# A change to a kernel

A Trainium2 kernel in raw Bass. Each change is traced through the code before it is run; then its result is given, and at the end why.

## The inputs

From the reference program:

~~~python
D_MODEL = 1024
BATCH = 1
SEQ = 512
DEPTH = 1
N_MIXERS = 4
N_SSD_LAYERS = (DEPTH + N_MIXERS - 1) // N_MIXERS
N_GLA_LAYERS = (DEPTH + N_MIXERS - 2) // N_MIXERS
N_RWKV_LAYERS = (DEPTH + N_MIXERS - 3) // N_MIXERS
N_S5_LAYERS = (DEPTH + N_MIXERS - 4) // N_MIXERS
DEEPNORM_ALPHA = (2 * DEPTH) ** 0.25
DEEPNORM_BETA = (8 * DEPTH) ** -0.25
LN_EPS = 1e-5
RMS_EPS = 1e-5
SSD_D_INNER = 2 * D_MODEL
SSD_HEAD_DIM = 64
SSD_N_HEADS = SSD_D_INNER // SSD_HEAD_DIM
SSD_N_GROUPS = 4
SSD_D_STATE = 128
SSD_CONV = 4
SSD_CHUNK = 64
SSD_CONV_DIM = SSD_D_INNER + 2 * SSD_N_GROUPS * SSD_D_STATE
SSD_IN_DIM = SSD_D_INNER + SSD_CONV_DIM + SSD_N_HEADS
GLA_N_HEADS = 4
GLA_D_K = D_MODEL // 2
GLA_D_V = D_MODEL
GLA_GATE_RANK = 16
GLA_TAU = 16.0
GLA_CHUNK = 64
GLA_IN_DIM = 2 * GLA_D_K + 2 * GLA_D_V + GLA_GATE_RANK
RWKV_HEAD_DIM = 64
RWKV_N_HEADS = D_MODEL // RWKV_HEAD_DIM
RWKV_DECAY_LORA = 64
RWKV_A_LORA = 64
RWKV_GATE_LORA = 160
RWKV_GN_EPS = 64e-5
TOP_K = 2
~~~

The reference program's inputs, by name, type and shape:

~~~text
x: float32 [1, 512, 1024]
c: float32 [1, 1024]
ada_w: float32 [1, 1024, 6144]
ada_b: float32 [1, 6144]
ln1_g: float32 [1, 1024]
ln1_b: float32 [1, 1024]
ln2_g: float32 [1, 1024]
ln2_b: float32 [1, 1024]
ssd_w_in: float32 [1, 1024, 5152]
ssd_conv_w: float32 [1, 4, 3072]
ssd_conv_b: float32 [1, 3072]
ssd_dt_bias: float32 [1, 32]
ssd_a_log: float32 [1, 32]
ssd_d: float32 [1, 32]
ssd_norm_g: float32 [1, 2048]
ssd_w_out: float32 [1, 2048, 1024]
gla_w_in: float32 [0, 1024, 3088]
gla_w_gate: float32 [0, 16, 512]
gla_b_gate: float32 [0, 512]
gla_norm_g: float32 [0, 1024]
gla_w_out: float32 [0, 1024, 1024]
rwkv_mu: float32 [0, 6, 1024]
rwkv_w_in: float32 [0, 3, 1024, 1024]
rwkv_w0: float32 [0, 1024]
rwkv_w_w1: float32 [0, 1024, 64]
rwkv_w_w2: float32 [0, 64, 1024]
rwkv_a0: float32 [0, 1024]
rwkv_w_a1: float32 [0, 1024, 64]
rwkv_w_a2: float32 [0, 64, 1024]
rwkv_w_g1: float32 [0, 1024, 160]
rwkv_w_g2: float32 [0, 160, 1024]
rwkv_k_k: float32 [0, 1024]
rwkv_k_a: float32 [0, 1024]
rwkv_r_k: float32 [0, 16, 64]
rwkv_gn_g: float32 [0, 1024]
rwkv_gn_b: float32 [0, 1024]
rwkv_w_out: float32 [0, 1024, 1024]
s5_w_in: float32 [0, 1024, 1024]
s5_a_re: float32 [0, 64, 64]
s5_a_im: float32 [0, 64, 64]
s5_log_dt: float32 [0, 64]
s5_b_re: float32 [0, 64, 64, 16]
s5_b_im: float32 [0, 64, 64, 16]
s5_c_re: float32 [0, 64, 16, 64]
s5_c_im: float32 [0, 64, 16, 64]
s5_d: float32 [0, 1024]
s5_w_glu: float32 [0, 1024, 2048]
s5_w_out: float32 [0, 1024, 1024]
moe_w_up: float32 [1, 16, 1024, 2048]
moe_w_down: float32 [1, 16, 1024, 1024]
router_w: float32 [1024, 16]
router_b: float32 [16]
~~~

## The kernel

This version passes the check below. Parts that the changes do not touch are left out, as marked.

~~~python
from contextlib import ExitStack
import numpy as np
import concourse.bass as bass
from concourse import mybir
F32 = mybir.dt.float32
F32R = mybir.dt.float32r
I32 = mybir.dt.int32
ALU = mybir.AluOpType
ACT = mybir.ActivationFunctionType
AX = mybir.AxisListType
ds = bass.ds
P = 128
D = 1024
T = 512
DC = D // P
TT = T // P
# ... lines 17 to 23 left out
XBC = 2
NT = XBC + GW // P
ZT = GW // P
COL_X, COL_B, COL_C, COL_DT = DI, 2 * DI, 2 * DI + G * NS, 2 * DI + 2 * G * NS
E = 16
# ... lines 29 to 32 left out
MU = DC + DC // 2
CONSTS = 16
RING = 4
AHEAD = 8
ROWS = 2 * T
BLOCKS = ROUNDS * E
def build(nc, x, c, ada_w, ada_b, ln1_g, ln1_b, ln2_g, ln2_b, w_in, conv_w, conv_b, dt_bias, a_log,
          d_skip, norm_g, w_out, w_up, w_down, router_w, router_b, out):
    ctx = ExitStack()
    with ctx:
# ... lines 43 to 59 left out
        before = place(P)
# ... lines 61 to 78 left out
        oacc = place(TT * D).rearrange("p (t n) -> p t n", t=TT)
# ... lines 80 to 86 left out
        both = place
# ... lines 88 to 97 left out
        raw = place(2 * DC * D).rearrange("p (i n) -> p i n", i=DC)
# ... lines 99 to 103 left out
        ysplit = place(2 * 4 * T).rearrange("p (s k t) -> p s k t", s=2, k=4)
# ... lines 105 to 107 left out
        stage = place(2 * D).rearrange("p (u n) -> p u n", u=2)
# ... lines 109 to 129 left out
        rstd4 = place(TT)
# ... lines 131 to 153 left out
        rows = place(2 * P, m_at + 256).rearrange("p (s n) -> p s n", s=2)
# ... lines 155 to 166 left out
        ring = place(RING * 2 * D).rearrange("p (u n) -> p u n", u=RING)
# ... lines 168 to 173 left out
        extra = place(4 * P).rearrange("p (t s) -> p t s", t=TT)
        xfull = yblk.rearrange("p (k s) -> p k s", k=DC)
# ... lines 176 to 190 left out
        red, red2, cnt = r4(TT, 1), r4(TT, 1), r4(1)
        cum = r4(TT + 1).rearrange("p (t e) -> p t e", e=E)
        place = space(half, "moe_r", 21200, F32R)
# ... lines 194 to 200 stand in the diff
        place = space(half, "moe_i", 2 * (BLOCKS + 2) + 2, I32)
        idx = place(2 * (BLOCKS + 2)).rearrange("p (b c) -> p b c", c=2)
        gix = place(1)
        six = place(1)
        half.close()
        ps = ctx.enter_context(nc.psum_tensor("ps", [P, 8, 512], F32))
        bank = lambda i: ps[:, i, :]
        bank4 = lambda i: ps[:, i, :].rearrange("p (c t) -> p c t", c=4)
# ... lines 209 to 215 left out
        s_uh, s_ul, s_unit = sems("s_uh s_ul s_unit")
# ... lines 217 to 222 left out
        s_out, s_oacc, s_adau, s_bc, s_bcu, s_accz = sems("s_out s_oacc s_adau s_bc s_bcu s_accz")
        s_adap, s_modt, s_rwp, s_rws, s_rwc, s_wo, s_prex, s_xfa, s_xfd, s_diag = sems("s_adap s_modt s_rwp s_rws s_rwc s_wo s_prex s_xfa s_xfd s_diag")
        s_n, s_fold, s_var1, s_sd1, s_shift, s_nrm, s_sum, s_lasth, s_lastl, s_row, s_done = sems("s_n s_fold s_var1 s_sd1 s_shift s_nrm s_sum s_lasth s_lastl s_row s_done")
        ld_zero, s_first, s_h2f, s_x1p, s_xg0, s_tokt = sems("ld_zero s_first s_h2f s_x1p s_xg0 s_tokt")
        s_h2t, s_h2tc, s_lg, s_mx, s_ex, s_mask, s_pos, s_nblk = sems("s_h2t s_h2tc s_lg s_mx s_ex s_mask s_pos s_nblk")
        s_wh, s_wl, s_wu = sems("s_wh s_wl s_wu")
        s_tab, s_tabc, s_sel, s_idxp, s_idx, s_gix, s_six, s_ready = sems("s_tab s_tabc s_sel s_idxp s_idx s_gix s_six s_ready")
        s_gate0, ld_h2, ld_g, ld_sc = sems("s_gate0 ld_h2 ld_g ld_sc")
        s_xgt, s_xeh, s_xel, s_gate, s_hid, s_hp, s_hTh, s_hTl, s_ye = sems("s_xgt s_xeh s_xel s_gate s_hid s_hp s_hTh s_hTl s_ye")
        ld_adaA = [sem(f"ld_adaA{i}") for i in range(DC)]
        ld_ada = [sem(f"ld_ada{i}") for i in range(2)]
        ld_u = [sem(f"ld_u{i}") for i in range(2)]
        ld_y = [sem(f"ld_y{i}") for i in range(TT)]
        ld_w = [sem(f"ld_w{i}") for i in range(RING)]
        ld_raw = [sem(f"ld_raw{i}") for i in range(2)]
        x_bank = lambda k: 1 + k % 6
# ... lines 239 to 244 stand in the diff
        ctx.enter_context(nc.allow_non_contiguous_dma("columns of a few constants"))
        block = ctx.enter_context(nc.Block())
        def groups(run, body, last):
            with run.Fori(0, G - 1) as g:
                body(g)
            last(G - 1)
        ZU, XU, OU = ZT, NT, 4
        TU = ZU + XU + OU
# ... lines 253 to 255 left out
        def unit_x(g, i):
            return i if isinstance(g, int) and g == 0 else TU * g + (i - TU + XU + ZU)
        def unit_o(g, q, last):
# ... lines 259 to 264 stand in the diff
        def _(sp):
            sp.dma_start(ccol, c.rearrange("a (p k) -> p (a k)", k=DC)).then_inc(ld_c, 16)
            adaA_v = ada_w.rearrange("l (p k) n -> p (l k) n", k=DC)
            for k in range(DC):
# ... lines 269 to 272 left out
                if k == DC - 3:
                    for t in range(TT):
                        sp.dma_start(oacc[:, t, :], x[0, t * P:(t + 1) * P, :]).then_inc(ld_x, 16)
            w_v = w_in.rearrange("l (k p) n -> p (l k) n", p=P)
            def load_tile(u, slot, col):
                if not (isinstance(u, int) and u < 2):
                    sp.wait_ge(s_ul, u - 1)
                sp.dma_start(stage[:, slot, :].rearrange("p (k n) -> p k n", k=DC), w_v[:, :, ds(col, P)]).then_inc(ld_u[slot], 16)
# ... lines 281 to 284 left out
            wo_v = w_out.rearrange("l (g k p) n -> p (l g) k n", p=P, k=4)
            def ada_piece(g, k):
                sp.wait_ge(s_adau, DC * g + max(k, 1))
                sp.dma_start(ada[:, k % 2, :], adaA_v[:, k, ds(g * D + 2 * D, D)]).then_inc(ld_ada[k % 2], 16)
            def mod_piece(k):
# ... lines 290 to 295 left out
                sp.dma_start(pieces[k], adaA_v[:, k, ds((G - 1) * D + 2 * D, D)]).then_inc(ld_adaA[k], 16)
            def last_turn():
                g = G - 1
                load_z = lambda i: load_tile(unit_z(g, i), i % 2, g * GW + i * P)
                def load_o(q):
                    sp.wait_ge(s_ul, unit_o(g, q, True) - 1)
                    n, kk = q // 2, q % 2
                    sp.dma_start(stage[:, q % 2, :].rearrange("p (k n) -> p k n", k=2),
                                 wo_v[:, g, 2 * kk:2 * kk + 2, n * 512:(n + 1) * 512]).then_inc(ld_u[q % 2], 16)
# ... lines 305 to 307 left out
                sp.dma_start(acc[0:1, :], ada_b[0:1, ds(g * D + 2 * D, D)]).then_inc(ld_bg, 16)
# ... lines 309 to 318 left out
                sp.wait_ge(s_unit, unit_z(G - 1, ZU))
# ... lines 320 to 327 left out
            def turn(g):
                load_z = lambda i: load_tile(unit_z(g, i), i % 2, g * GW + i * P)
                load_z(0)
                load_z(1)
                sp.wait_ge(s_accz, g + 1)
                sp.dma_start(acc[0:1, :], ada_b[0:1, ds(g * D + 2 * D, D)]).then_inc(ld_bg, 16)
                ada_piece(g, 0)
                ada_piece(g, 1)
                load_z(2)
                ada_piece(g, 2)
                load_z(3)
# ... lines 339 to 346 stand in the diff
                    ada_piece(g, 2 * i + 5)
                for i in range(2, NT):
                    load_x(g + 1, i)
                for q in range(OU):
                    load_o(q)
            groups(sp, turn, lambda g: last_turn())
            up_v = w_up.rearrange("l e (k p) n -> (l e) p k n", p=P)
            dn_v = w_down.rearrange("l e (k p) n -> (l e) p k n", p=P)
            def load_up(e, i):
                sp.dma_start(ring[:, i % RING, :], up_v[ds(e, 1), :, i, :].rearrange("a p n -> p (a n)")).then_inc(ld_w[i % RING], 16)
# ... lines 357 to 378 stand in the diff
            for i in range(4, DC):
                load_raw(i)
# ... lines 381 to 401 stand in the diff
                load_down(E - 1, j)
            sp.wait_ge(s_x1p, 2 * final + 2)
            sp.wait_ge(s_xgt, 2 * final + 2)
            sp.wait_ge(s_first, 1)
            for t in range(TT):
                if t == 1:
                    sp.wait_ge(s_hp, 2 * final + 4)
                sp.dma_start(xt[:, t, :], ydram[t * P:(t + 1) * P, :]).then_inc(ld_y[t], 16)
                sp.dma_start(second[t], ydram[T + t * P:T + (t + 1) * P, :]).then_inc(ld_y[t], 16)
                if t == 1:
                    sp.wait_ge(s_wl, moe_unit(final, MU + RING - 3))
# ... lines 413 to 422 left out
        def _(pool):
# ... lines 424 to 447 left out
            def unit_low(u, slot, to=None):
                to = wsplit[:, slot] if to is None else to
                pool.wait_ge(s_uh, u + 1)
                pool.tensor_tensor(to[:, 1, :], stage[:, slot, :], to[:, 0, :].bitcast(F32), ALU.subtract).then_inc(s_ul, 1)
            pool.wait_ge(s_dth, 1)
            pool.tensor_tensor(dtsplit[1], wdt, dtsplit[0].bitcast(F32), ALU.subtract).then_inc(s_dtl, 1)
            for k in range(0, DC, 2):
                pool.wait_ge(s_hinh, k + 1)
                pool.tensor_tensor(hin[:, 1, k, :], hraw[:, k % 4, :], hin[:, 0, k, :].bitcast(F32), ALU.subtract).then_inc(s_hinl, 1)
# ... lines 457 to 470 left out
            def turn(g, last):
                heads_after = {1: (0, 1), 2: (2,), 3: (3,), 4: (4, 5), 5: (6, 7)}
                for i in range(TU - (XU if last else 0)):
                    unit_low(TU * g + (XU + i), i % 2, wlate[i - 6] if last and i >= 6 else None)
                    for h in heads_after.get(i, ()):
                        decayed_c(g, h)
                    if i == (5 if last else 7):
                        for q in (1, 2, 3):
                            pool.wait_ge(s_sq, 4 * g + q + 1)
                            if q > 1:
                                pool.wait_ge(s_sqs, 3 * g + q - 1)
                            pool.tensor_tensor(squares[0], squares[0], squares[q], ALU.add).then_inc(s_sqs, 1)
# ... lines 483 to 488 left out
            def gather(n):
                pool.wait_ge(s_idx, n + 1)
                pool.wait_ge(s_xgt, 2 * n)
                pool.tensor_copy(gix, idx[:, ds(n, 1), 0]).then_inc(s_gix, 1)
                pool.wait_ge(s_gix, n)
                pool.sem_inc(s_ready, 1)
                pool.indirect_dma_start(xg, None, h2d, bass.IndirectOffsetOnAxis(ap=gix, axis=0),
                                        bounds_check=T - 1, oob_is_err=False).then_inc(ld_g, 16)
            def select(n):
                pool.wait_ge(s_idxp, n)
                pool.tensor_copy(tabc[:, :, 0:5], tab[:, :, ds(n, 1), :].rearrange("p t a c -> p t (a c)")).then_inc(s_tabc, 1)
                pool.wait_ge(s_tabc, n + 1)
                pool.sem_inc(s_ready, 1)
# ... lines 502 to 504 left out
            def widen(n, count):
                cols = (slice(None), slice(None), ds(n * (D // E), D // E))
                row = lambda a: lnr[:, a:a + 1, ds(n * (D // E), D // E)].broadcast_to([P, TT, D // E])
                pool.tensor_tensor(x1[cols], xt[cols], row(0), ALU.mult).then_inc(s_x1p, 1)
                pool.wait_ge(s_x1p, 2 * count + 1)
                pool.tensor_tensor(x1[cols], x1[cols], row(1), ALU.add).then_inc(s_x1p, 1)
            def scatter(n, rows):
                pool.wait_ge(ld_sc, 16 * n + 16)
                pool.tensor_copy(six, idx[:, ds(n, 1), 1]).then_inc(s_six, 1)
                pool.wait_ge(s_ye, n + 2)
                pool.wait_ge(s_six, n + 1)
                pool.sem_inc(s_ready, 1)
                pool.indirect_dma_start(ydram, bass.IndirectOffsetOnAxis(ap=six, axis=0), rows, None,
                                        bounds_check=ROWS - 1, oob_is_err=False).then_inc(ld_sc, 16)
            pool.wait_ge(ld_zero, 32)
            pool.wait_ge(s_xgt, 2)
# ... lines 521 to 525 left out
            pool.wait_ge(s_fold, 4 + 1)
            widen(0, 0)
            select(3)
# ... lines 529 to 539 stand in the diff
                    op = pool.tensor_scalar((sel, extra)[e][:, t, :], iota, tokt[:, e, t:t + 1], None, ALU.is_equal)
                op.then_inc(s_sel, 1)
            pool.wait_ge(s_idxp, final + 2)
            pool.tensor_copy(tokl, idx[:, ds(final - 1, 2), 0]).then_inc(s_tokt, 1)
# ... lines 544 to 548 left out
            pool.wait_ge(s_sel, final + 3)
            pool.sem_inc(s_ready, 1)
            back_rows(0)
            back_rows(1)
            pool.wait_ge(s_x1p, 2 * final + 2)
            pool.wait_ge(ld_sc, 16 * final)
            pool.sem_inc(s_first, 1)
# ... lines 556 to 561 left out
        def _(act):
            act.sem_inc(s_e, 1)
            act.dma_start(rows[0:96, 0, :], conv_w.rearrange("a k (j p) -> (a k j) p", p=P)).then_inc(ld_small, 16)
            act.dma_start(rows[96:120, 0, :], conv_b.rearrange("a (j p) -> (a j) p", p=P)).then_inc(ld_small, 16)
            act.dma_start(rows[0:16, 1, :], norm_g.rearrange("a (j p) -> (a j) p", p=P)).then_inc(ld_small, 16)
            act.dma_start(rows[16:24, 1, :], ln1_g.rearrange("a (j p) -> (a j) p", p=P)).then_inc(ld_small, 16)
            act.dma_start(rows[24:32, 1, :], ln1_b.rearrange("a (j p) -> (a j) p", p=P)).then_inc(ld_small, 16)
# ... lines 569 to 574 left out
            def unit_high(u, slot, nth):
                act.wait_ge(ld_u[slot], 16 * nth)
                if not (isinstance(u, int) and u < 2):
                    act.wait_ge(s_unit, u - 1)
                act.activation(wsplit[:, slot, 0, :], stage[:, slot, :], ACT.Identity).then_inc(s_uh, 1)
            act.wait_ge(ld_wdt, 16)
            act.activation(dtsplit[0], wdt, ACT.Identity).then_inc(s_dth, 1)
            act.wait_ge(ld_small, 16 * 8)
            act.activation(aneg[0:32, :], aneg[0:32, :], ACT.Exp).then_inc(s_prea, 1)
            for k in range(DC):
                act.wait_ge(s_hraw, k + 1)
                act.activation(hin[:, 0, k, :], hraw[:, k % 4, :], ACT.Identity).then_inc(s_hinh, 1)
# ... lines 587 to 589 left out
            act.activation(dtv[0][0:32], ps[0:32, 3, :], ACT.Identity, bias=dtb[0:32]).then_inc(s_prea, 1)
# ... lines 591 to 604 left out
            def silu(g, i):
                act.wait_ge(s_cv, NT * g + i + 1)
                to = bT if i == 0 else cT if i == 1 else xT[:, i - XBC, :]
# ... lines 608 to 622 left out
            def turn(g, last):
# ... lines 624 to 668 left out
                if last:
                    act.wait_ge(s_abc, HG * G)
                    for i in (6, 7):
                        act.wait_ge(ld_u[i % 2], 16 * (TU // 2 * g + (XU // 2 + i // 2 + 1)))
                        act.activation(wlate[i - 6][:, 0, :], stage[:, i % 2, :], ACT.Identity).then_inc(s_uh, 1)
# ... lines 674 to 703 left out
            def half_rows(h):
# ... lines 705 to 707 left out
                act.activation(preT[h % 4], bank4(turn_bank(h)), ACT.Identity).then_inc(s_h2tc, 1)
# ... lines 709 to 711 left out
            def fold_diagonals():
# ... lines 713 to 715 left out
                for a, col in enumerate((rowa, rowb)):
                    for k in range(DC):
                        op = act.activation(diag[a][:, k, :], ident, ACT.Identity, scale=col[:, k:k + 1])
                    op.then_inc(s_diag, 1)
            def fold_copy(i):
                act.wait_ge(s_rws, 2 + i)
                n = i % 2
                act.activation(modr[:, 2 - i // 2, n * 512:(n + 1) * 512], bank(fold_bank[i]), ACT.Identity).then_inc(s_fold, 1)
            def normalise(t):
                act.wait_ge(s_shift, t + 1)
                act.wait_ge(s_h2t, TT + t + 1)
# ... lines 727 to 738 stand in the diff
            for h in range(TT + 1):
                half_rows(h)
            deviation(0)
# ... lines 742 to 751 left out
            def rows_high(n, j):
                act.wait_ge(s_xgt, 2 * n + j + 1)
                act.activation(xe[:, 0, 4 * j:4 * j + 4, :], bank4(4 + j), ACT.Identity).then_inc(s_xeh, 1)
            def hidden_high(n, j, to):
# ... lines 756 to 776 stand in the diff
                high(b, 6)
                high(b, 7)
                for i in range(DC, MU - 1):
                    high(b, i)
                gates(b)
                if not last:
                    rows_high(b + 1, 0)
                    rows_high(b + 1, 1)
                high(b, MU - 1)
                if last:
                    hidden_high(b, 0, xe)
                    hidden_high(b, 1, xe)
                for i in range(3):
                    high(b + 1, i)
# ... lines 791 to 798 left out
            act.wait_ge(s_xgt, 1)
            for k in range(4):
                op = act.activation(xfull[:, k, :], ps[:, 4, k * P:(k + 1) * P], ACT.Identity, bias=rowb[:, k:k + 1], scale=rowa[:, k:k + 1])
            op.then_inc(s_xfa, 1)
            act.wait_ge(s_fold, 4)
            act.activation(lnr, lnr, ACT.Identity, scale=ALPHA).then_inc(s_fold, 1)
# ... lines 805 to 811 stand in the diff
            act.wait_ge(s_ye, final + 1)
            act.wait_ge(s_wu, moe_unit(final + 1, 1))
            act.activation(rows2[:, 0, :], yblk, ACT.Identity).then_inc(s_lasth, 1)
# ... lines 815 to 818 left out
        def _(dve):
            for s in (s_oacc, s_var, s_stu, s_adau, s_yl, s_bcu, s_ye):
                dve.sem_inc(s, 1)
# ... lines 822 to 838 left out
            def hin_low(k):
                dve.wait_ge(s_hinh, k + 1)
                dve.tensor_tensor(hin[:, 1, k, :], hraw[:, k % 4, :], hin[:, 0, k, :].bitcast(F32), ALU.subtract).then_inc(s_hinv, 1)
# ... lines 842 to 851 left out
            def xbc_taps(g):
                dve.tensor_copy(gtaps[:, :, 0:1], taps[:, :, ds(g + 16, 1)]).then_inc(s_gtap, 1)
                dve.tensor_copy(gtaps[:, :, 1:2], taps[:, :, ds(g + 20, 1)]).then_inc(s_gtap, 1)
                dve.tensor_copy(gtaps[:, :, 2:NT], taps[:, :, ds(4 * g, 4)]).then_inc(s_gtap, 1)
# ... lines 856 to 921 left out
            def residual(n, t):
                cols = slice(n * 512, (n + 1) * 512)
                i = n * TT + t
                o, to = oacc[:, t, cols], xt[:, t, cols]
# ... lines 926 to 945 left out
            def turn(g, last):
# ... lines 947 to 986 left out
                for q in range(4):
                    dve.wait_ge(s_yh, 4 * g + q + 1)
                    dve.scalar_tensor_tensor(ysplit[:, 1, q, :], yT[:, q, :], gnd[:, 0, q:q + 1], ysplit[:, 0, q, :].bitcast(F32), ALU.mult, ALU.subtract).then_inc(s_yl, 1)
                if not last:
                    xbc_tile(g + 1, 2)
                dve.wait_ge(s_oacc, 8 * g + 1)
                dve.wait_ge(s_ms, g + 1)
                dve.tensor_scalar(rstd4, ps[:, 4, 0:TT], 1.0 / GW, EPS, ALU.mult, ALU.add).then_inc(s_var, 1)
# ... lines 995 to 997 left out
                dve.reciprocal(rstd4, rstd4).then_inc(s_rs, 1)
# ... lines 999 to 1002 left out
                if last:
                    router_weights()
                    dve.wait_ge(ld_x2, 16 * TT)
                    residual(0, 0)
                    residual(0, 1)
# ... lines 1008 to 1025 stand in the diff
            dve.wait_ge(s_prea, 2)
            dve.tensor_scalar(aneg[0:32, :], aneg[0:32, :], -1.0, None, ALU.mult).then_inc(s_dtv, 1)
            v, ev, uv, cv, lv = (a[0:32] for a in dtv)
# ... lines 1029 to 1037 left out
            step(dve.tensor_tensor(cv, ev, cv, ALU.subtract))
# ... lines 1039 to 1058 left out
            for g in range(G):
                dve.scalar_tensor_tensor(acg[32:64, g, :], stk[0:32], gmask[0:32, g:g + 1], acg[0:32, g, :].bitcast(F32), ALU.mult, ALU.subtract).then_inc(s_dtv, 1)
# ... lines 1061 to 1073 left out
            groups(dve, lambda g: turn(g, False), lambda g: turn(g, True))
# ... lines 1075 to 1078 left out
            def modulate(t):
                dve.wait_ge(s_nrm, t + 1)
                dve.wait_ge(s_fold, 4)
                link(dve.tensor_tensor(h2f[t], xt[:, t, :], modr[:, 2, :], ALU.mult))
# ... lines 1083 to 1092 stand in the diff
            residual(1, 2)
            scale(1)
            residual(1, 3)
# ... lines 1096 to 1103 left out
            dve.tensor_tensor(prob, prob, b3(red), ALU.subtract).then_inc(s_mx, 1)
# ... lines 1105 to 1157 left out
            def slots(n):
# ... lines 1159 to 1161 left out
                dve.tensor_scalar(wslot[:, ds(n, 1)], ps[:, b, 2:3], ps[:, b, 3:4], None, ALU.add).then_inc(s_idx, 1)
# ... lines 1163 to 1170 left out
            def rows_low(n, j):
                dve.wait_ge(s_xeh, 2 * n + j + 1)
                h = slice(4 * j, 4 * j + 4)
                dve.tensor_tensor(xe[:, 1, h, :], bank4(4 + j), xe[:, 0, h, :].bitcast(F32), ALU.subtract).then_inc(s_xel, 1)
# ... lines 1175 to 1181 stand in the diff
                dve.wait_ge(s_hTh, 2 * n + j + 3)
                h = slice(4 * j, 4 * j + 4)
                dve.tensor_tensor(to[:, 1, h, :], bank4(4 + j), to[:, 0, h, :].bitcast(F32), ALU.subtract).then_inc(s_hTl, 1)
            def evacuate(n, u, to, first_bank):
                dve.wait_ge(s_wu, u)
                two = lambda a: a.rearrange("p (n f) -> p n f", n=2)
                dve.scalar_tensor_tensor(two(to), ps[:, first_bank:first_bank + 2, :], wslot[:, ds(n, 1)], two(modr[:, 3, :]),
                                         ALU.mult, ALU.mult).then_inc(s_ye, 1)
# ... lines 1190 to 1205 stand in the diff
                low(b, 6)
                low(b, 7)
                low(b, DC)
                if not last:
                    slots(b + 2)
                low(b, DC + 1)
                low(b, DC + 2)
                hidden(b, 0)
                hidden(b, 1)
                if not last:
                    rows_low(b + 1, 0)
                    rows_low(b + 1, 1)
                low(b, MU - 1)
                if last:
                    hidden_low(b, 0, xe)
                    hidden_low(b, 1, xe)
                for i in range(3):
                    low(b + 1, i)
                dve.wait_ge(ld_sc, 16 * (b - 1) + 16)
                evacuate(b - 1, moe_unit(b, MU), yblk, 6)
            for t in range(TT):
                modulate(t)
            dve.wait_ge(s_xgt, 2)
            for k in range(4, DC):
                op = dve.tensor_scalar(xfull[:, k, :], ps[:, 5, (k - 4) * P:(k - 3) * P], rowa[:, k:k + 1], rowb[:, k:k + 1], ALU.mult, ALU.add)
            op.then_inc(s_xfd, 1)
            dve.wait_ge(s_bcu, 2 * G + 1)
            moe_first()
            for r in range(1, ROUNDS):
                these = slice(r * E, (r + 1) * E)
                dve.tensor_copy(tab[:, :, these, 0:4], tab[:, :, 0:E, 0:4])
                op = dve.tensor_scalar(tab[:, :, these, 4], pm, float(-1 - P * r), None, ALU.add)
# ... lines 1238 to 1244 stand in the diff
            dve.wait_ge(s_lasth, 1)
            dve.tensor_tensor(rows2[:, 1, :], yblk, rows2[:, 0, :].bitcast(F32), ALU.subtract).then_inc(s_lastl, 1)
            dve.wait_ge(s_wu, moe_unit(final + 1, RING))
            for n in range(2):
                dve.scalar_tensor_tensor(ylast[:, n * 512:(n + 1) * 512], bank(n), wslot[:, ds(final, 1)], modr[:, 3, n * 512:(n + 1) * 512],
                                         ALU.mult, ALU.mult).then_inc(s_ye, 1)
            two = lambda a: a.rearrange("p (n f) -> p n f", n=2)
            def stats(t):
                dve.wait_ge(s_row, t + 1)
                for n in range(2):
                    op = dve.bn_stats(st6[:, t, n, :], bank(row_bank[t] + n))
                link(op)
                dve.bn_aggr(mv[:, t, :], st6[:, t].rearrange("p s n -> p (s n)")).then_inc(s_var1, 1)
            def finish(t):
# ... lines 1259 to 1263 left out
                for n in range(2 if t == TT - 1 else 1):
                    cols = slice(n * 512, (n + 1) * 512) if t == TT - 1 else slice(0, D)
                    dve.scalar_tensor_tensor(xt[:, t, cols], xt[:, t, cols], rstd[:, t:t + 1], lnr2[:, 1, cols], ALU.mult, ALU.add).then_inc(s_done, 1)
# ... lines 1267 to 1273 left out
        def _(pe):
            mm = nc.tensor.matmul
# ... lines 1276 to 1281 left out
            nc.tensor.transpose(ps[:, 0, 0:120], rows[0:120, 0, :], ident[0:120, 0:120]).then_inc(s_rowp, 1)
            nc.tensor.transpose(ps[:, 0, 128:160], rows[0:32, 1, :], ident[0:32, 0:32]).then_inc(s_rowp, 1)
            mm(ps[:, 0, 192:208], halves[0:2, :], dsrow[0:2, :], start=True, stop=True).then_inc(s_rowp, 1)
# ... lines 1285 to 1297 left out
            def parts(slot, k, n):
                return wsplit[:, slot, 0, :].rearrange("p (k n) -> p k n", k=k), wsplit[:, slot, 1, :].rearrange("p (k n) -> p k n", k=k)
            def tile(u, slot, to):
                pe.wait_ge(s_ul, u + 1)
                wh, wl = parts(slot, DC, P)
# ... lines 1303 to 1377 left out
            def project(n, t):
# ... lines 1379 to 1385 left out
                for kk in range(2):
# ... lines 1387 to 1389 left out
                    for k2 in range(2):
                        k = 2 * kk + k2
                        wh, wl = (part[:, s, k2 * 512:(k2 + 1) * 512] for s in range(2))
# ... lines 1393 to 1462 left out
            def turn(g, last):
# ... lines 1464 to 1474 left out
                for k in range(TT):
                    if k == 0:
                        pe.wait_ge(s_cv, NT * g + NT)
                    if k == 1:
                        pe.wait_ge(s_oacc, 8 * g + 1)
# ... lines 1480 to 1501 left out
                if not last:
                    pe.wait_ge(s_adau, DC * g + DC + 1)
                    pe.wait_ge(s_e, HG * g + HG + 1)
                    for n in range(2):
                        mm(bank(2 + n), ones, acc[:, n * 512:(n + 1) * 512], start=True, stop=True).then_inc(s_bc, 1)
# ... lines 1507 to 1516 left out
                for t in range(TT):
                    op = mm(ps[:, 4, t:t + 1], squares[0][:, t * P:(t + 1) * P], ones[:, 0:1], start=True, stop=True)
                op.then_inc(s_ms, 1)
                if not last:
                    for i in range(4, NT):
                        xbc_tile(g + 1, i)
                pe.wait_ge(s_yl, 4 * g + 5)
# ... lines 1524 to 1541 stand in the diff
            for k in range(3, DC - 1):
                mod_piece(k)
            pe.wait_ge(s_mask, 1)
            mm(ps[:, 7, 0:(TT + 1) * E], ones, cum.rearrange("p t e -> p (t e)"), start=True, stop=False)
            mm(ps[:, 7, 0:TT * E], before, mask.rearrange("p t e -> p (t e)"), start=False, stop=True).then_inc(s_pos, 1)
            mod_piece(DC - 1)
            pe.wait_ge(ld_bg, 16 * G)
            for n in range(2):
                mm(bank(2 + n), ones, acc[:, n * 512:(n + 1) * 512], start=False, stop=True).then_inc(s_bc, 1)
            def slot_rows(n):
                pe.wait_ge(s_sel, n + 1)
                for t in range(TT):
                    op = mm(ps[:, 6 if isinstance(n, int) and n == 0 else 4, 0:4], sel[:, t, :], tabc[:, t, 0:4], start=(t == 0), stop=(t == TT - 1))
                op.then_inc(s_idxp, 1)
            def turn_rows(n):
                pe.wait_ge(ld_g, 16 * n)
                pe.wait_ge(s_idx, n + 2)
                for j in range(2):
                    for k in range(4):
                        d = 4 * j + k
                        op = nc.tensor.transpose(ps[:, 4 + j, k * P:(k + 1) * P], xg[:, d * P:(d + 1) * P], ident)
                    op.then_inc(s_xgt, 1)
            def turn_hidden(n):
                for j in range(2):
                    pe.wait_ge(s_hid, 2 * n + j + 3)
                    for k in range(4):
                        d = 4 * j + k
                        op = nc.tensor.transpose(ps[:, 4 + j, k * P:(k + 1) * P], hid[:, d * P:(d + 1) * P], ident)
                    op.then_inc(s_hp, 1)
            def products(to, xh, xl, wh, wl, start, stop):
                n = range(len(to))
                for i in n:
                    mm(to[i], xh, wh[i], start=start, stop=False)
                for i in n:
                    mm(to[i], xh, wl[i], start=False, stop=False)
                for i in n:
# ... lines 1578 to 1593 stand in the diff
                pe.wait_ge(ld_raw[0], 16 * 4)
                for i in range(4):
                    raw_unit(i, range(4)).then_inc(s_wu, 1)
                    if i == 1:
# ... lines 1598 to 1618 stand in the diff
                        products([bank(n) for n in range(2)], x[0], x[1], cols[0][0:2], cols[1][0:2], True, False)
                        pe.wait_ge(s_hid, 2 * b + 2)
                        products([bank(n) for n in range(2, 4)], x[0], x[1], cols[0][2:4], cols[1][2:4], True, False).then_inc(s_wu, 1)
                    else:
                        products([bank(n) for n in range(4)], x[0], x[1], cols[0], cols[1], False, i == DC - 1).then_inc(s_wu, 1)
                    if i == 1:
                        pe.wait_ge(s_xel, 2 * b + 2)
                        turn_hidden(b - 1)
                    if i == 4 and not last:
                        pe.wait_ge(s_hTl, 2 * b)
                        slot_rows(b + 2)
                if not last:
                    turn_rows(b + 1)
                pe.wait_ge(s_hTl, 2 * b)
                pe.wait_ge(s_ye, b)
                for j in range(4):
                    down(moe_unit(b, DC + j), j, 6, hT)
                    if last and j == 1:
                        turn_hidden(b)
            pe.sem_inc(s_wu, AHEAD)
            pe.sem_inc(s_hp, 2)
            pe.wait_ge(s_sel, 1)
            pe.wait_ge(s_nrm, TT)
            for j in range(2):
                for k in range(4):
                    d = 4 * j + k
                    for t in range(TT):
                        op = mm(ps[:, 4 + j, k * P:(k + 1) * P], xt[:, t, d * P:(d + 1) * P], sel[:, t, :].bitcast(F32), start=(t == 0), stop=(t == TT - 1))
                op.then_inc(s_xgt, 1)
            pe.wait_ge(s_tabc, 1)
            slot_rows(0)
            pe.wait_ge(s_bcu, 2 * G + 1)
            pe.wait_ge(s_fold, 4)
# ... lines 1652 to 1658 stand in the diff
            for j in range(4):
                down(moe_unit(final + 1, j), j, 0, xe)
            def row_sums(t):
                pe.wait_ge(s_sum, 2 * t + 2)
                if t == 3:
                    pe.wait_ge(s_ye, final + 3)
                for n in range(2):
                    mm(bank(row_bank[t] + n), ident, x1[:, t, n * 512:(n + 1) * 512], start=True, stop=False)
                if t == 0:
                    pe.wait_ge(s_sel, final + 5)
# ... lines 1669 to 1672 left out
                for n in range(2):
                    if t == 0:
                        pe.wait_ge(s_ye, final + 2 + n)
                    op = mm(bank(row_bank[t] + n), extra[:, t, :], ylast[:, n * 512:(n + 1) * 512], start=False, stop=True)
                op.then_inc(s_row, 1)
            pe.wait_ge(s_ye, final + 1)
# ... lines 1679 to 1695 left out
~~~

## The check

Each version is built for the chip and then run in the instruction-level simulator with its race detector on. The run must end, and the outputs must be finite and agree with the reference within bounds. A version can fail by a data race, a semaphore race, a deadlock, NaN or inf, wrong values, a read of memory that it has not written, or a refusal by the build. The simulator fills memory that was never written with NaN and refuses most reads of bytes that still belong to an earlier tile. The race detector takes semaphore waits and drains, with what follows from them, as order. Queue order serves between TensorE's matmuls and transposes, except in the row-tile case below; on another engine it does not order a compute instruction's write after an earlier compute instruction's read, whatever the distance. It also counts as data races, when nothing orders them, two engines on one PSUM bank and 32-partition quadrant, reads included; two matmuls from different row tiles of one tiling mode into one bank and quadrant; and two Pool instructions in which different Q7 cores both read or both write the same 16 partitions, the cores being counted from each operand's start partition. A wait on an engine's compute instruction covers its earlier compute instructions. Most reads of SBUF or PSUM bytes last written under another tensor's name are refused, padding included.

## Change 1, to the kernel above

~~~diff
--- before.py
+++ after.py
@@ -194,7 +194,7 @@
         wr = place(RING * 4 * D).rearrange("p (u s n) -> p u s n", u=RING, s=2)
         xe = place(2 * DC * P).rearrange("p (s k t) -> p s k t", s=2, k=DC)
         hT = place(2 * DC * P).rearrange("p (s k t) -> p s k t", s=2, k=DC)
-        rows2 = wr[:, 0, 0, :].rearrange("p (s n) -> p s n", s=2)
+        rows2 = wr[:, 2, 0, :].rearrange("p (s n) -> p s n", s=2)
         sel = place(TT * P).rearrange("p (t s) -> p t s", t=TT)
         tabc = place(TT * 6).rearrange("p (t c) -> p t c", t=TT)
         whi = place(TT * E).rearrange("p (t e) -> p t e", t=TT)
@@ -239,6 +239,7 @@
         mod_bank = lambda k: 0 if k < 4 else 7
         fold_bank = (0, 4, 1, 0)
         wo_bank = lambda i: (0, 1, 4)[i % 3]
+        out_bank = lambda t: (6, 7, 2, 3)[t]
         turn_bank = lambda h: 6 + h % 2
         x_banks = (0, 6, 7, 1)
         row_bank = (2, 4, 6, 0)
@@ -259,6 +260,7 @@
             return TU * g + (XU + ZU + (0 if last else XU) + q)
         def moe_unit(b, i, first=False):
             return AHEAD + i if first else MU * b + (AHEAD + i - 4)
+        part_slot = lambda i: (i + 2) % RING
         def moe_loads(b, i):
             return 16 * (MU // RING) * b + 16 * (i // RING)
         @block.sync
@@ -339,8 +341,9 @@
                 ada_piece(g, 3)
                 def load_o(q):
                     sp.wait_ge(s_ul, unit_o(g, q, False) - 1)
-                    sp.dma_start(stage[:, q % 2, :].rearrange("p (k n) -> p k n", k=4),
-                                 wo_v[:, ds(g, 1), :, q * 256:(q + 1) * 256].rearrange("p a k n -> p (a k) n")).then_inc(ld_u[q % 2], 16)
+                    n, kk = q // 2, q % 2
+                    sp.dma_start(stage[:, q % 2, :].rearrange("p (k n) -> p k n", k=2),
+                                 wo_v[:, ds(g, 1), 2 * kk:2 * kk + 2, n * 512:(n + 1) * 512].rearrange("p a k n -> p (a k) n")).then_inc(ld_u[q % 2], 16)
                 for i in range(2):
                     load_x(g + 1, i)
                     ada_piece(g, 2 * i + 4)
@@ -357,22 +360,22 @@
             def load_down(e, j):
                 sp.dma_start(ring[:, j % RING, :].rearrange("p (k n) -> p k n", k=2),
                              dn_v[ds(e, 1), :, 2 * j:2 * j + 2, :].rearrange("a p k n -> p (a k) n")).then_inc(ld_w[j % RING], 16)
-            def load_raw(i):
-                sp.dma_start(raw[:, i, :], up_v[0, :, i, :]).then_inc(ld_raw[i // 4], 16)
+            def load_raw(i, e=0):
+                sp.dma_start(raw[:, i, :], up_v[e, :, i, :]).then_inc(ld_raw[i // 4], 16)
             for i in range(RING):
-                sp.sem_inc(ld_w[i], 32)
+                sp.sem_inc(ld_w[i], 48)
             sp.wait_ge(s_yl, 4 * G + 1)
             sp.wait_ge(s_adap, 3)
             for i in range(4):
                 load_raw(i)
             sp.wait_ge(s_wo, TT)
-            load_up(1, 0)
-            load_up(1, 1)
+            load_up(1, 4)
+            load_up(1, 5)
             sp.wait_ge(s_wo, 2 * TT)
             mod_piece(DC - 2)
             mod_piece(DC - 1)
-            load_up(1, 2)
-            load_up(1, 3)
+            load_up(1, 6)
+            load_up(1, 7)
             sp.wait_ge(s_lg, 2 * TT)
             sp.wait_ge(s_rws, 5)
             sp.wait_ge(s_adap, DC - 1)
@@ -381,21 +384,27 @@
             for t in range(TT):
                 sp.wait_ge(s_h2f, t + 1)
                 sp.dma_start(h2d[t * P:(t + 1) * P, :], oacc[:, t, :]).then_inc(ld_h2, 16)
+            for i in range(4):
+                sp.wait_ge(s_wu, AHEAD + i + 1)
+                load_raw(i, 1)
             sp.wait_ge(s_nblk, 1)
             final = sp.value_load(nblk_i[0:1, 1:2], min_val=E - 1, max_val=BLOCKS - 1)
             def load_rest(b, up_e, dn_e):
-                for i in range(RING, MU):
+                for i in range(DC if isinstance(b, int) else RING, MU):
                     sp.wait_ge(s_wl, moe_unit(b, i) - RING + 1)
                     if i < DC:
                         load_up(up_e, i)
                     else:
                         load_down(dn_e, i - DC)
-            with sp.Fori(1, final) as b:
-                load_rest(b, sp.snap(b % E), sp.snap((b + (E - 1)) % E))
-                up_n = sp.snap((b + 1) % E)
+            def load_next(b, up_n):
                 for i in range(RING):
                     sp.wait_ge(s_wl, moe_unit(b, MU + i) - RING + 1)
                     load_up(up_n, i)
+            load_rest(1, 1, 0)
+            load_next(1, 2)
+            with sp.Fori(2, final) as b:
+                load_rest(b, sp.snap(b % E), sp.snap((b + (E - 1)) % E))
+                load_next(b, sp.snap((b + 1) % E))
             load_rest(final, E - 1, E - 2)
             for j in range(RING):
                 sp.wait_ge(s_wl, moe_unit(final, MU + j) - RING + 1)
@@ -529,11 +538,14 @@
             pool.wait_ge(s_tab, 2)
             pool.wait_ge(s_nblk, 1)
             final = pool.value_load(nblk_i[0:1, 1:2], min_val=E - 1, max_val=BLOCKS - 1)
-            with pool.Fori(1, final) as b:
+            def turn(b, e):
                 gather(b + 1)
-                widen(pool.snap(b % E), b)
+                widen(e, b)
                 select(b + 3)
                 scatter(b - 1, yblk)
+            turn(1, 1)
+            with pool.Fori(2, final) as b:
+                turn(b, pool.snap(b % E))
             widen(E - 1, final)
             def back_rows(e):
                 for t in range(TT):
@@ -727,12 +739,12 @@
                 act.activation(xt[:, t, :], xt[:, t, :], ACT.Identity, bias=shift[:, t:t + 1], scale=rstd[:, t:t + 1]).then_inc(s_nrm, 1)
             def high(b, i):
                 act.wait_ge(ld_w[i % RING], moe_loads(b, i))
-                if isinstance(b, int):
-                    act.wait_ge(s_wu, AHEAD + 2 * (i + 1))
+                if isinstance(b, int) and b == 1 and i < DC:
+                    act.wait_ge(s_wu, AHEAD + (6, 8, 10, 12)[i - 4])
                 else:
                     act.wait_ge(s_wu, moe_unit(b, i) - RING + 1)
-                act.activation(wr[:, i % RING, 0, :], ring[:, i % RING, :], ACT.Identity).then_inc(s_wh, 1)
-            act.sem_inc(s_wh, AHEAD + DC)
+                act.activation(wr[:, part_slot(i), 0, :], ring[:, i % RING, :], ACT.Identity).then_inc(s_wh, 1)
+            act.sem_inc(s_wh, AHEAD + DC + 4)
             act.sem_inc(s_hTh, 2)
             act.sem_inc(s_xeh, 2)
             fold_diagonals()
@@ -756,21 +768,20 @@
                 act.wait_ge(s_hp, 2 * n + j + 3)
                 act.activation(to[:, 0, 4 * j:4 * j + 4, :], bank4(4 + j), ACT.Identity).then_inc(s_hTh, 1)
             def gates(b):
-                if isinstance(b, int):
+                if isinstance(b, int) and b == 0:
                     act.wait_ge(s_gate0, 1)
                 else:
                     act.wait_ge(s_wu, moe_unit(b, DC))
                 for j in range(2):
                     act.activation(sgate[:, j * 512:(j + 1) * 512], bank(j), ACT.Silu).then_inc(s_gate, 1)
             def moe_first():
-                high(1, 0)
-                high(1, 1)
                 gates(0)
-                rows_high(1, 0)
+                high(1, 4)
+                act.wait_ge(s_xgt, 2 + 1)
+                act.activation(extra, bank4(4), ACT.Identity).then_inc(s_xeh, 1)
                 rows_high(1, 1)
-                high(1, 2)
             def moe(b, last):
-                for i in range(3, 6):
+                for i in range(5 if isinstance(b, int) else 3, 6):
                     high(b, i)
                 hidden_high(b - 1, 0, hT)
                 hidden_high(b - 1, 1, hT)
@@ -805,7 +816,8 @@
             moe_first()
             act.wait_ge(s_nblk, 1)
             final = act.value_load(nblk_i[0:1, 1:2], min_val=E - 1, max_val=BLOCKS - 1)
-            with act.Fori(1, final) as b:
+            moe(1, False)
+            with act.Fori(2, final) as b:
                 moe(b, False)
             moe(final, True)
             high(final + 1, 3)
@@ -1008,18 +1020,14 @@
                     centre_weights()
                     residual(0, 2)
                     residual(0, 3)
-                for q in range(0 if last else OU):
-                    for j in range(2):
-                        if j:
-                            dve.wait_ge(s_unit, unit_o(g, q, last) + 1)
+                for n in range(0 if last else 2):
+                    for t in range(TT):
+                        if t < TT - 1:
+                            dve.wait_ge(s_out, 6 * g + 3 * n + t + 1)
                         else:
-                            dve.wait_ge(s_out, OU * g + q + 1)
-                        if q == 0 and j == 0:
-                            dve.wait_ge(ld_zero, 32)
-                        for t in (2 * j, 2 * j + 1):
-                            o = oacc[:, t, q * 256:(q + 1) * 256]
-                            op = dve.scalar_tensor_tensor(o, ps[:, 6 + j, (t % 2) * 256:(t % 2 + 1) * 256], rstd4[:, t:t + 1], o, ALU.mult, ALU.add)
-                        op.then_inc(s_oacc, 1)
+                            dve.wait_ge(s_unit, unit_o(g, 2 * n + 1, last) + 1)
+                        o = oacc[:, t, n * 512:(n + 1) * 512]
+                        dve.scalar_tensor_tensor(o, bank(out_bank(t)), rstd4[:, t:t + 1], o, ALU.mult, ALU.add).then_inc(s_oacc, 1)
             dve.wait_ge(s_rowc, 3)
             xbc_taps(0)
             dve.wait_ge(s_const, CONSTS)
@@ -1083,10 +1091,10 @@
                 dve.tensor_tensor(h2f[t], h2f[t], modr[:, 1, :], ALU.add).then_inc(s_h2f, 1)
             def low(b, i):
                 dve.wait_ge(s_wh, moe_unit(b, i) + 1)
-                dve.tensor_tensor(wr[:, i % RING, 1, :], ring[:, i % RING, :], wr[:, i % RING, 0, :].bitcast(F32), ALU.subtract).then_inc(s_wl, 1)
-            dve.sem_inc(s_wl, AHEAD + DC)
+                dve.tensor_tensor(wr[:, part_slot(i), 1, :], ring[:, i % RING, :], wr[:, part_slot(i), 0, :].bitcast(F32), ALU.subtract).then_inc(s_wl, 1)
+            dve.sem_inc(s_wl, AHEAD + DC + 4)
             dve.sem_inc(s_hid, 2)
-            dve.sem_inc(s_xel, 2)
+            dve.sem_inc(s_xel, 3)
             residual(1, 0)
             residual(1, 1)
             scale(0)
@@ -1175,7 +1183,7 @@
             def hidden(b, j):
                 half = slice(j * 512, (j + 1) * 512)
                 dve.wait_ge(s_gate, 2 * b + j + 1)
-                if isinstance(b, int):
+                if isinstance(b, int) and b == 0:
                     dve.wait_ge(s_wu, AHEAD + DC)
                 dve.tensor_tensor(hid[:, half], sgate[:, half], bank(2 + j), ALU.mult).then_inc(s_hid, 1)
             def hidden_low(n, j, to):
@@ -1190,16 +1198,13 @@
             def moe_first():
                 slots(0)
                 slots(1)
-                low(1, 0)
                 slots(2)
-                low(1, 1)
-                rows_low(1, 0)
+                low(1, 4)
                 rows_low(1, 1)
                 hidden(0, 0)
                 hidden(0, 1)
-                low(1, 2)
             def moe(b, last):
-                for i in range(3, 6):
+                for i in range(5 if isinstance(b, int) else 3, 6):
                     low(b, i)
                 hidden_low(b - 1, 0, hT)
                 hidden_low(b - 1, 1, hT)
@@ -1238,7 +1243,8 @@
             op.then_inc(s_tab, 1)
             dve.wait_ge(s_nblk, 1)
             final = dve.value_load(nblk_i[0:1, 1:2], min_val=E - 1, max_val=BLOCKS - 1)
-            with dve.Fori(1, final) as b:
+            moe(1, False)
+            with dve.Fori(2, final) as b:
                 moe(b, False)
             moe(final, True)
             low(final + 1, 3)
@@ -1524,18 +1530,23 @@
                 if last:
                     last_tiles()
                 for q in range(0 if last else OU):
+                    n, kk = q // 2, q % 2
                     pe.wait_ge(s_ul, unit_o(g, q, last) + 1)
-                    wh, wl = parts(q % 2, 4, 256)
-                    for j in range(2):
-                        if q:
-                            pe.wait_ge(s_oacc, 8 * g + 2 * q + j)
-                        for t in (2 * j, 2 * j + 1):
-                            to, tt = ps[:, 6 + j, (t % 2) * 256:(t % 2 + 1) * 256], slice(t * P, (t + 1) * P)
-                            for k in range(4):
-                                mm(to, ysplit[:, 0, k, tt], wh[:, k, :], start=(k == 0), stop=False)
-                                mm(to, ysplit[:, 0, k, tt], wl[:, k, :], start=False, stop=False)
-                                op = mm(to, ysplit[:, 1, k, tt], wh[:, k, :], start=False, stop=(k == 3))
-                        op.then_inc(s_unit if j else s_out, 1)
+                    if q == 0:
+                        pe.wait_ge(s_bcu, 2 * g + 3)
+                    wh, wl = parts(q % 2, 2, 512)
+                    for t in range(TT):
+                        tt = slice(t * P, (t + 1) * P)
+                        if n and kk == 0:
+                            pe.wait_ge(s_oacc, 8 * g + 1 + t + 1)
+                        for k2 in range(2):
+                            k = 2 * kk + k2
+                            mm(bank(out_bank(t)), ysplit[:, 0, k, tt], wh[:, k2, :], start=(k == 0), stop=False)
+                            mm(bank(out_bank(t)), ysplit[:, 0, k, tt], wl[:, k2, :], start=False, stop=False)
+                            op = mm(bank(out_bank(t)), ysplit[:, 1, k, tt], wh[:, k2, :], start=False, stop=(k == 3))
+                        if kk and t < TT - 1:
+                            op.then_inc(s_out, 1)
+                    op.then_inc(s_unit, 1)
             pe.wait_ge(s_tok, 1)
             pe.wait_ge(s_el, 1)
             groups(pe, lambda g: turn(g, False), lambda g: turn(g, True))
@@ -1578,16 +1589,17 @@
                     op = mm(to[i], xl, wh[i], start=False, stop=stop)
                 return op
             def down(u, j, first_bank, rows):
-                slot = j % RING
+                slot = part_slot(j)
                 pe.wait_ge(s_wl, u + 1)
                 for kk in range(2):
                     k = 2 * j + kk
                     cols = [[wr[:, slot, s, kk * D + n * 512:kk * D + (n + 1) * 512] for n in range(2)] for s in range(2)]
                     op = products([bank(first_bank), bank(first_bank + 1)], rows[:, 0, k, :], rows[:, 1, k, :], cols[0], cols[1], k == 0, k == DC - 1)
                 op.then_inc(s_wu, 1)
-            def raw_unit(i, banks):
+            def raw_unit(i, banks, rows=None):
+                x = xfull if rows is None else rows
                 for n in banks:
-                    op = mm(bank(n), xfull[:, i, :], raw[:, i, n * 512:(n + 1) * 512], start=(i == 0), stop=(i == DC - 1))
+                    op = mm(bank(n), x[:, i, :], raw[:, i, n * 512:(n + 1) * 512], start=(i == 0), stop=(rows is None and i == DC - 1))
                 return op
             def moe_first():
                 pe.wait_ge(s_xfa, 1)
@@ -1598,21 +1610,50 @@
                         slot_rows(1)
                 pe.wait_ge(s_xfd, 1)
                 pe.wait_ge(ld_raw[1], 16 * 4)
-                for i in range(4, DC):
-                    op = raw_unit(i, range(2))
-                    if i == 5:
+                for i in (4, 5):
+                    raw_unit(i, range(4)).then_inc(s_wu, 1)
+                    if i == 4:
                         pe.wait_ge(s_idx, 2)
                         slot_rows(2)
+                for i in (6, 7):
+                    op = raw_unit(i, range(2))
                 op.then_inc(s_gate0, 1)
                 turn_rows(1)
+                for i in (6, 7):
+                    raw_unit(i, range(2, 4)).then_inc(s_wu, 1)
+            def moe_second():
+                b = 1
+                pe.wait_ge(ld_raw[0], 16 * 8)
+                pe.wait_ge(s_xeh, 3)
+                for i in range(4):
+                    if i == 0:
+                        pe.wait_ge(s_gate, 2)
+                        raw_unit(i, range(2), extra)
+                        pe.wait_ge(s_hid, 4)
+                        raw_unit(i, range(2, 4), extra).then_inc(s_wu, 1)
+                    else:
+                        raw_unit(i, range(4), extra).then_inc(s_wu, 1)
+                    if i == 1:
+                        pe.wait_ge(s_xel, 4)
+                        turn_hidden(0)
                 for i in range(4, DC):
-                    raw_unit(i, range(2, 4)).then_inc(s_wu, 1)
+                    pe.wait_ge(s_wl, moe_unit(b, i) + 1)
+                    cols = [[wr[:, part_slot(i), s, n * 512:(n + 1) * 512] for n in range(4)] for s in range(2)]
+                    products([bank(n) for n in range(4)], xe[:, 0, i, :], xe[:, 1, i, :], cols[0], cols[1], False, i == DC - 1).then_inc(s_wu, 1)
+                    if i == 4:
+                        pe.wait_ge(s_hTl, 2)
+                        slot_rows(3)
+                turn_rows(2)
+                pe.wait_ge(s_hTl, 2)
+                pe.wait_ge(s_ye, 1)
+                for j in range(4):
+                    down(moe_unit(b, DC + j), j, 6, hT)
             def moe(b, last):
                 for i in range(DC):
                     if i % 4 == 0:
                         pe.wait_ge(s_xel, 2 * b + i // 4 + 1)
                     pe.wait_ge(s_wl, moe_unit(b, i) + 1)
-                    cols = [[wr[:, i % RING, s, n * 512:(n + 1) * 512] for n in range(4)] for s in range(2)]
+                    cols = [[wr[:, part_slot(i), s, n * 512:(n + 1) * 512] for n in range(4)] for s in range(2)]
                     x = [xe[:, s, i, :] for s in range(2)]
                     if i == 0:
                         pe.wait_ge(s_gate, 2 * b)
@@ -1652,7 +1693,8 @@
             moe_first()
             pe.wait_ge(s_nblk, 1)
             final = pe.value_load(nblk_i[0:1, 1:2], min_val=E - 1, max_val=BLOCKS - 1)
-            with pe.Fori(1, final) as b:
+            moe_second()
+            with pe.Fori(2, final) as b:
                 moe(b, False)
             moe(final, True)
             pe.wait_ge(s_hTl, 2 * final + 2)
~~~

### Trace

1. Inventory, in diff order.
- `rows2` moves to `wr` slot 2.
- `out_bank` = (6,7,2,3); `part_slot(i)` = (i+2)%4.
- `load_o` in the loop turns now brings two k rows by 512 columns.
- `load_raw` takes an expert. `ld_w` is seeded with 48. The preload is `load_up(1, 4..7)`. Expert 1's raw rows 0..3 are loaded after `s_wu`.
- Block 1 is peeled on SP, Pool, ACT, DVE and PE.
- ACT `high` gets new waits, and `extra` holds half of block 1's rows.
- `s_wh` and `s_wl` seeds grow by 4; the `s_xel` seed becomes 3.
- The DVE output loop is rewritten, and its `dve.wait_ge(ld_zero, 32)` goes.
- The PE output loop is rewritten over four banks with an `s_bcu` wait. `moe_second` is new.

2. Shapes of the output weights. `stage[:, q % 2, :]` has 1024 elements, seen as 2 by 512. The source `wo_v[:, ds(g,1), 2*kk:2*kk+2, n*512:(n+1)*512]` is 1*2 by 512. `parts(q % 2, 2, 512)` matches. For q=0..3, (n,kk) is (0,0),(0,1),(1,0),(1,1). Each bank starts at k=0 and stops at k=3, and one output is 512 fp32, exactly one bank. Legal.

3. Output counts. PE increments `s_out` for t=0,1,2 when kk=1, so 3 per n and 6 per turn. DVE waits for `6*g + 3*n + t + 1`: turn 0 gives 1,2,3 then 4,5,6; turn 1 begins at 7. For t=3 DVE waits for `unit_o(g, 2*n+1)+1` on `s_unit`, which the final product of that q increments. `s_oacc` starts at 1 and gains 8 per turn. PE for n=1, kk=0 waits for 8g+2+t, which is the evacuation of that same bank. The counts close.

4. Could banks 2 and 3 still hold the broadcast `mm(bank(2 + n), ones, acc...)`? `s_bcu` starts at 1, and after G turns the code waits for 2G+1, so turn g ends at 2g+3. The new `pe.wait_ge(s_bcu, 2 * g + 3)` covers both. Whether another product of the turn, such as an `xbc_tile`, uses bank 2 or 3 lies in left-out lines; not decided here.

5. The removed block carried one further wait: `if q == 0 and j == 0: dve.wait_ge(ld_zero, 32)`, directly before the first DVE write to `oacc`. What does it guard? 32 means two completed DMAs. Pool also waits for `ld_zero` 32 before it begins gathers and scatters to `ydram`, which has `ROWS = 2*T` rows. `oacc` covers T rows of D, so two DMAs out of a zeroed `oacc` would fill `ydram` exactly. `oacc` was first loaded with x; the last turn waits for `ld_x2` before `residual`, which takes `oacc` and `xt` together. So `oacc` must be an accumulator starting from zero, consistent with it being the DMA source. The issuing lines are left out, but the position of the wait fits only a write-after-read guard on `oacc`.

6. Does anything in the new loop replace it? The new DVE loop waits only for `s_out` or `s_unit`, then does `dve.scalar_tensor_tensor(o, bank(out_bank(t)), rstd4[:, t:t + 1], o, ...)` with output `o`. At g=0, n=0, t=0 that is `s_out >= 1`. PE's producer waits for `s_ul`, `s_bcu`, `s_yl` and `s_oacc`; none is a DMA completion of the zero copies. Per the Trainium skill's DMA page, the ordering an author has is the completion semaphore at its full increment. Issue on a queue does not prove that the DMA's read of `oacc` has ended. The printed wait of Pool comes after the turns and feeds nothing back to DVE's turn 0. So the DMA read of `oacc` and DVE's write are unordered in the printed lines.

7. Remaining places: raw rows against `wr`. The old waits `AHEAD + 2*(i+1)` show that `wr` slot s shares bytes with raw rows 2s and 2s+1 (4096 against 2048 elements). New: i=4 takes slot 2, raw 4 and 5, and waits for AHEAD+6, when units 0..5 are done. i=5 takes slot 3 and waits for AHEAD+8. i=6 takes slot 0, raw 0 and 1 in their second use, and waits for AHEAD+10. i=7 takes slot 1 and waits for AHEAD+12. All agree with PE's increments. `load_raw(i, 1)` waits for `AHEAD+i+1`, the first use of row i.

8. Unit counts for block 1. `moe_unit(1,i)` = 16+i. `s_wh` and `s_wl` start at 20, and low(1,4) waits for `s_wh` 21. `s_wu`: 8+8 after `moe_first`, 20 after four raw units, 24 after the up part, which is what `gates(1)` awaits. `ld_w`: 48+16=64=`moe_loads(1,4)`. SP `load_rest(1,1,0)` at i=8 waits for `s_wl` 21, and `load_next` for 25+i. Closed.

9. `extra`. ACT writes it at `s_xgt` 3, giving `s_xeh` 3; `rows_high(1,1)` gives 4. DVE goes from `s_xel` 3 to 4. PE waits for `s_xeh` 3 before reading, and for `s_xel` 4 before `turn_hidden(0)` writes bank 4, so ACT's read of bank 4 is covered. `s_gate` 2 and `s_hid` 4 guard banks 0,1 and 2,3. No waiting cycle: high(1,6) needs raw units 0 and 1 only, which do not need it.

10. Slots at the end: down j=0 uses slot 2, and `rows2` in slot 2 is written after `moe_unit(final+1,1)`, so it is free by then.

11. Weighing. The expert-block rework is consistent. The missing `ld_zero` wait leaves DVE's first write to `oacc` unordered with the copies that read it, and banks 2 and 3 add an unresolved possibility of the same kind. Timing would probably keep the values right, so the race detector is expected to speak first. The reservation is that the DMA's issuing lines are unseen. Forecast: a data race on `oacc` in the first turn.

Verdict before the run: it fails with a data race (chance of passing: 27 in 100).

### Result

The version failed with a data race.

~~~text
RaceCondition: Single-core race (core 0)
WRITE(both) without proper synchronization with prior op READ(both) that updates ld_zero to 32, but this WRITE only waited on ld_zero >= 0. The prior op is SDMA packets on SWDGE queue 0 (qPoolDynamic) engines 0,1,2,3,4,5,6,7,8,9,10,11,12,13,14,15 (#1 on engine 0).
Prior Instruction I-625 :  PL DMACopy out=[dt.float32@ydram_set+524288:[[1024, 128], [131072, 4], [1, 1024]]] in=[dt.float32@both_set+1435:[[10178, 128], [1024, 4], [1, 1024]]] queue=qPoolDynamic mode=Copy oob_is_err=True cce_op=AluOpType.bypass single_packet=False ant_dge_precooked=False  update:S[ld_zero]+=16
Current Instruction I-2405 : DVE TensorScalarPtr wait:S[s_out]>=R[DVE_tmp_2402] out=[dt.float32@both_set+1435:[[10178, 128], [1, 512]]] in=[dt.float32@ps_set+3072:[[4096, 128], [1, 512]], dt.float32@ssd_set+20480:[[23724, 128], [1, 1]], dt.float32@both_set+1435:[[10178, 128], [1, 512]]] op0=AluOpType.mult reverse0=False op1=AluOpType.add reverse1=False apply_transpose=False is_tensor_scalar_addr=False is_scalar_tensor_tensor=True is_tensor_tensor_scan=False negate_second_output=False  update:S[s_oacc]++1
~~~

## Trying a fix

Steps 5 and 6 found this. I-625 is the Pool-queue DMA that reads `oacc` into `ydram` and brings `ld_zero` to 32; I-2405 is the new DVE write to the same `both_set+1435`, waiting only on `s_out`. The repair restores the wait for 32 before the first evacuation.

~~~diff
--- before.py
+++ after.py
@@ -1023,4 +1023,6 @@
                 for n in range(0 if last else 2):
                     for t in range(TT):
+                        if n == 0 and t == 0:
+                            dve.wait_ge(ld_zero, 32)
                         if t < TT - 1:
                             dve.wait_ge(s_out, 6 * g + 3 * n + t + 1)
~~~

The full count of 32 orders both zero copies before every `oacc` write of the loop, since DVE reaches the later writes only after this wait. The wait stood at the same point in the passing kernel and changes no count, so a deadlock is unlikely. The risk is a second fault that the race hid: use of banks 2 and 3 around the loop in left-out lines, or the peeled block 1. The traced counts there close, so a pass is more likely than not. Chance of passing: 72 in 100.

The patched version passed the check.

The run confirms that the wait closes the reported race and that no further fault shows in the check; the patched version was not run on a chip. In the passing kernel the wait for `ld_zero` came after the first wait on `s_out`, and in the patch it comes before it; the first evacuation follows both waits either way. The patch cures the fault by putting back the order that the kernel had before the change. It keeps the four output banks and the peeled block 1. DVE's first evacuation of each loop turn must again follow both copies, so an evacuation ahead of them is given up.

## Why change 1 failed

The rule is write after read across a DMA: a write to bytes that a DMA reads needs an order after that read, and the message asks for it through `ld_zero`. The Trainium skill's DMA page agrees that the full completion increment is the order a kernel author has. Before the change, DVE's own wait for 32 gave it; Pool's printed wait on the same semaphore comes after its turns, and nothing that DVE waits for in turn 0 follows it, so it does not order this write.

On a chip the same order is absent. An overtaken read would put partial sums into `ydram` instead of the initial contents. Whether the DMA is ever that late is not run.

The trace in hindsight. Steps 5 and 6 decided it: the removed wait was noticed, its write-after-read purpose inferred, and `s_out >= 1` found to carry no DMA completion. Step 5 rested on left-out lines for the issue of the copies and for their source. The message settles both for the copy that it names. It does not show that `oacc` holds zeros at that time, which step 5 also inferred.

The doubt in step 4 about banks 2 and 3 is settled for the check by the patched version, which keeps `out_bank` and the `s_bcu` wait. The lines that steps 7 to 10 found closed also stand in the patched version. The remark in step 11 that timing would keep the values right is a guess, not run.

To carry over. When a loop is rewritten with new indices, list every wait of the removed block, one-time waits under a condition included. For a wait on a DMA that reads the buffer about to be overwritten, check that the write still comes after a wait for the DMA's full count, made by the writing engine itself or by an engine whose later signal it waits for.
